# A change to a kernel

A Trainium2 kernel in raw Bass. Each change is traced through the code before it is run; then its result is given, and at the end why.

## The inputs

From the reference program:

~~~python
D_MODEL = 1024
BATCH = 1
SEQ = 2048
DEPTH = 1
DEC_BATCH = 8
DEC_SEQ = 8
PAST_LEN = 16384
PAGE_SIZE = 128
N_MEM = 256
MIX_WIDTH = 2 * D_MODEL
ML_WIDTH = D_MODEL
ML_HEADS = 4
ML_HEAD_DIM = ML_WIDTH // ML_HEADS
CONV_CH = D_MODEL // 2
CONV_K = 3
XA_WIDTH = D_MODEL // 2
XA_HEADS = 4
XA_HEAD_DIM = XA_WIDTH // XA_HEADS
CHUNK = 64
EPS = 1e-6
IN_SIZES = [ML_WIDTH] * 5 + [ML_HEADS, ML_HEADS] + [CONV_CH] * 4 + [XA_WIDTH] * 2
IN_COLS = sum(IN_SIZES)
kernel_name = "hybrid_mlstm_shortconv_memxattn_step"
_drawn_inputs = setup_inputs
def setup_inputs(seed: int = 0) -> dict:
    key = jax.random.key(seed)
    ks = jax.random.split(key, 20)
    nrm = jax.random.normal
    f32 = jnp.float32
    x_prompt = nrm(ks[0], (BATCH, SEQ, D_MODEL), f32)
    x_sample = nrm(ks[1], (DEC_BATCH, DEC_SEQ, D_MODEL), f32)
    state_mlstm_C = 0.05 * nrm(ks[2], (DEPTH, DEC_BATCH, ML_HEADS, ML_HEAD_DIM, ML_HEAD_DIM), f32)
    state_mlstm_n = 0.5 * nrm(ks[3], (DEPTH, DEC_BATCH, ML_HEADS, ML_HEAD_DIM), f32)
    state_mlstm_m = jax.random.uniform(ks[4], (DEPTH, DEC_BATCH, ML_HEADS), f32, 0.0, 4.0)
    state_conv = 0.5 * nrm(ks[5], (DEPTH, DEC_BATCH, CONV_K - 1, CONV_CH), f32)
    cache_mem_k = nrm(ks[6], (DEPTH, DEC_BATCH, N_MEM, XA_HEADS, XA_HEAD_DIM), f32)
    cache_mem_v = nrm(ks[7], (DEPTH, DEC_BATCH, N_MEM, XA_HEADS, XA_HEAD_DIM), f32)
    mem_prompt = nrm(ks[8], (BATCH, N_MEM, D_MODEL), f32)
    g_norm = 1.0 + 0.05 * nrm(ks[9], (DEPTH, D_MODEL), f32)
    w_in = nrm(ks[10], (DEPTH, D_MODEL, IN_COLS), f32) * D_MODEL ** -0.5
    forget_bias = jnp.tile(jnp.linspace(3.0, 6.0, ML_HEADS, dtype=f32), (DEPTH, 1))
    b_if = jnp.concatenate([0.1 * nrm(ks[11], (DEPTH, ML_HEADS), f32),
                            forget_bias + 0.1 * nrm(ks[12], (DEPTH, ML_HEADS), f32)], axis=-1)
    g_head = 1.0 + 0.05 * nrm(ks[13], (DEPTH, ML_WIDTH), f32)
    conv_w = nrm(ks[14], (DEPTH, CONV_K, CONV_CH), f32) * CONV_K ** -0.5
    conv_b = 0.02 * nrm(ks[15], (DEPTH, CONV_CH), f32)
    g_mem = 1.0 + 0.05 * nrm(ks[16], (DEPTH, D_MODEL), f32)
    w_mem_kv = nrm(ks[17], (DEPTH, D_MODEL, 2 * XA_WIDTH), f32) * D_MODEL ** -0.5
    w_out = nrm(ks[18], (DEPTH, MIX_WIDTH, D_MODEL), f32) * MIX_WIDTH ** -0.5
    g_final = 1.0 + 0.05 * nrm(ks[19], (D_MODEL,), f32)
    return {"x_prompt": x_prompt, "x_sample": x_sample,
            "state_mlstm_C": state_mlstm_C, "state_mlstm_n": state_mlstm_n,
            "state_mlstm_m": state_mlstm_m, "state_conv": state_conv,
            "cache_mem_k": cache_mem_k, "cache_mem_v": cache_mem_v,
            "mem_prompt": mem_prompt,
            "g_norm": g_norm, "w_in": w_in, "b_if": b_if, "g_head": g_head,
            "conv_w": conv_w, "conv_b": conv_b, "g_mem": g_mem, "w_mem_kv": w_mem_kv,
            "w_out": w_out, "g_final": g_final}
def setup_inputs(seed=0):
    import zlib
    import numpy as np
    out = dict(_drawn_inputs(seed))
    spreads = {}
    factors = {'g_head': 2.912, 'conv_b': 8.0, 'cache_mem_k': 3.737, 'cache_mem_v': 2.917}
    for name, (base, spread) in spreads.items():
        noise = np.random.default_rng([zlib.crc32(name.encode()), seed]).standard_normal(out[name].shape)
        drawn = base * np.exp(spread * noise) if base else spread * noise
        out[name] = __import__('jax').numpy.asarray(drawn.astype(out[name].dtype))
    for name, factor in factors.items():
        out[name] = (out[name] * factor).astype(out[name].dtype)
    return out
~~~

## The kernel

This version passes the check below. Parts that the changes do not touch are left out, as marked.

~~~python
from contextlib import ExitStack
import concourse.bass as bass
from concourse import mybir
F32 = mybir.dt.float32
F32R = mybir.dt.float32r
ALU = mybir.AluOpType
ACT = mybir.ActivationFunctionType
AX = mybir.AxisListType
P = 128
D = 1024
KD = D // P
T = 2048
# ... lines 13 to 15 left out
NT = T // P
# ... lines 17 to 27 left out
KM = 8
SQ = 32
# ... lines 30 to 37 left out
def wait(eng, sem, value):
    if isinstance(value, int) and value <= 0:
        return
    eng.wait_ge(sem, value)
def layer(nc, x_prompt, x_sample, st_C, st_n, st_m, st_conv, mem_k, mem_v, mem_prompt,
# ... lines 43 to 46 left out
    with ctx:
        S, X, M = (Semaphores(nc, stage) for stage in ("proj", "attend", "recur"))
# ... lines 49 to 53 left out
        w = dict(
            qk=dram("scr_qk", (16, P, TT)), xa=dram("scr_xa", (8, P, TT)), vo=dram("scr_vo", (16, P, TS)), vob=dram("scr_vob", (3, T // SQ, SQ, SQ, SQ)), z=dram("scr_z", (8, P, TT)),
# ... lines 56 to 64 left out
        def overlay(at, name, shape, dt=F32):
# ... lines 66 to 69 left out
        last_y = overlay(0, "last_y", [P, 2, KM, P], F32R)
# ... lines 71 to 76 left out
        yh, yl = (overlay(137216 + 4 * D * i, name, [P, KM, P], F32R) for i, name in enumerate(("out_yh", "out_yl")))
# ... lines 78 to 97 left out
        wmh, wml = sb(ctx, "wm_h", [P, KM, D], F32R), sb(ctx, "wm_l", [P, KM, D], F32R)
# ... lines 99 to 116 left out
PASS = 2 * HALF
# ... lines 118 to 125 left out
    at = a - PASS * s
# ... lines 127 to 150 left out
def pair_weights(w_in, kind, i):
    rows = w_in[0].rearrange("(k p) n -> p k n", p=P)
    if kind in ("u", "cv"):
        first, second = {"u": (1, 2), "cv": (0, 3)}[kind]
        return [(slice(P * j, P * (j + 1)), rows[:, :, COL_CV + a * CC + P * i:COL_CV + a * CC + P * (i + 1)])
                for j, a in enumerate((first, second))]
    at = FIRST_COLUMN[kind] + 2 * P * i
    return [(slice(0, 2 * P), rows[:, :, at:at + 2 * P])]
# ... lines 159 to 166 left out
class Counts:
    def __init__(self):
# ... lines 169 to 173 left out
        for s, kind, i in JOBS:
# ... lines 175 to 184 left out
            if kind == "gate":
# ... lines 186 to 188 left out
                continue
# ... lines 190 to 197 left out
            elif kind in ("u", "cv"):
# ... lines 199 to 211 left out
def project(nc, block, S, X, sb, bank, ident, w, xf, convw, wstage, xh, xl, rows, junk, raw, work, yh, yl, columns, x_prompt, x_sample,
# ... lines 213 to 254 left out
    th = (work[:, 0:PASS], work[:, PASS + 2:2 * PASS + 2])
# ... lines 256 to 270 left out
    def moved(u):
        return sum(1 if x < 2 else len(pieces(0, x - 2)) for x in range(u + 1))
# ... lines 273 to 293 left out
        s, at = q // UNITS_A_PASS, place(q) - after
        return at // EVERY if s < PASSES - 1 and at >= 0 and at % EVERY == 0 and at // EVERY < 6 else None
    def dest(q, n):
        s, kind, i = JOBS[q]
        c = slice(PASS * s, PASS * (s + 1))
        to, at = {"qk": (w["qk"], 2 * i), "z": (w["z"], 2 * i),
                  "qx": (w["xa"], 2 * i), "zx": (w["xa"], 4 + 2 * i), "cv": (w["yc"], i)}[kind]
        return to[at + n, :, c]
    def store_squares(sp, q, n, sem):
        s, kind, i = JOBS[q]
        f, made = 2 * (i % 4) + n, stage[:, CN.pair[q] % 2, n, :]
        groups = (min(T, PASS * (s + 1)) - PASS * s) // SQ
        to = w["vob"][("v", "o", "qk").index(kind), PASS // SQ * s:PASS // SQ * s + groups]
        for b in range(4):
            sp.dma_start(to[:, :, 4 * f + b, :].rearrange("g i j -> i g j"),
                         made[SQ * b:SQ * (b + 1), 0:SQ * groups].rearrange("p (g j) -> p g j", j=SQ)).then_inc(sem, 16)
        if s == PASSES - 1 and kind != "qk":
            sp.dma_start(w["vo"][8 * (kind == "o") + f], made[:, SQ * groups:PASS]).then_inc(sem, 16)
# ... lines 312 to 321 left out
    def tile_pieces(s, i):
        return sum(len(pieces(x + 1, j)) for x in range(s + 1) for j in range(6) if (x, j) <= (s, i))
    @block.sync
    def _(sp):
# ... lines 326 to 358 left out
        def store(q):
# ... lines 360 to 370 left out
            for n in stored_rows(kind)[::-1]:
                if kind in ("z", "zx"):
                    sp.wait_ge(S["post"], CN.posted[q][0] + 2 - n)
                elif kind == "cv":
# ... lines 375 to 385 left out
        def load_x(q):
            i = turned_tile(q, LOADS)
            if i is not None:
# ... lines 389 to 397 left out
                for f in range(4):
                    sp.dma_start(x_squares(n)[SQ * f:SQ * (f + 1)].rearrange("p k (g c) -> p k g c", c=SQ),
                                 rows.rearrange("(g r) (k f c) -> f r k g c", r=SQ, f=4, c=SQ)[f]).then_inc(S["x_squares_loaded"], 16)
        def spread_rate(q):
            i = turned_tile(q, RATES)
            if i is not None:
# ... lines 404 to 408 left out
            if i is not None:
# ... lines 410 to 472 left out
        def conv_weight(q):
            k = (q - G - 1) // 6
            if q > G and (q - G) % 6 == 1 and k < 4:
                wait(sp, S["wc_low"], k)
                sp.dma_start(wstage[:, :], w_out[0, (KM + k) * P:(KM + k + 1) * P, :]).then_inc(S["wstage_loaded"], 16)
# ... lines 478 to 513 left out
    def _(pool):
# ... lines 515 to 546 left out
        def rstd(q):
            i = turned_tile(q, SQUARES)
            if i is None:
# ... lines 550 to 558 left out
            c = slice(i, i + 1)
# ... lines 560 to 582 left out
    def _(pe):
# ... lines 584 to 677 left out
        for q in range(N):
            if JOBS[q][1] == "gate":
# ... lines 680 to 682 left out
                continue
# ... lines 684 to 706 left out
    def _(act):
        def w_high(q, b):
# ... lines 709 to 715 left out
            act.activation(halves(q, b)[0], source(q, b), ACT.Copy).then_inc(S["w_high"], 1)
        def x_high(q, b):
            if first_of_pass(q):
# ... lines 719 to 722 left out
                act.activation(xh[:, b], xf[:, b], ACT.Copy).then_inc(S["x_high"], 1)
        def evacuate(q, i):
# ... lines 725 to 728 left out
            if i in (0, 1, 2, 4):
# ... lines 730 to 735 left out
                act.activation(snap[:, n, :], g if n == 1 else b, ACT.Copy).then_inc(S["snap"], 1)
# ... lines 737 to 745 left out
        def tanh(q, n):
# ... lines 747 to 751 left out
            dst = thc[:, :] if kind == "cv" else th[n]
# ... lines 753 to 770 left out
        def gate_chain(q):
# ... lines 772 to 782 left out
            if at == 24:
                act.wait_ge(S["columns_turned"], 1)
                for n, name in enumerate(("gc", "wsc", "emc")):
                    act.activation(columns[name][:, :, :], bank[6][:, n * R96:n * R96 + H * NT].rearrange("p (h c) -> p h c", h=H),
                                   ACT.Copy).then_inc(S["columns_made"], 1)
                act.wait_ge(S["gate_set"], 7)
                for j in range(4):
                    rows = slice(32 * j, 32 * j + DT)
                    act.activation(columns["sg"][rows], bank[7][rows, 0:24].rearrange("p (n i h) -> p n i h", n=3, i=2),
                                   ACT.Copy).then_inc(S["columns_made"], 1)
        def small_back(q):
            if q == 3:
                act.wait_ge(S["small_turned"], 1)
                act.activation(small[:, :], bank[7][:, 0:88], ACT.Copy).then_inc(S["small_ready"], 1)
                act.activation(work[:, 2104:2112], bank[7][:, 0:8], ACT.Copy).then_inc(S["small_ready"], 1)
            if q == G + 19:
                act.wait_ge(S["states_turned"], 1)
                act.activation(crow, bank[7][0:72, 0:P], ACT.Copy).then_inc(S["crow_ready"], 1)
        def conv_weight(q):
            at = q - G - 4
            if at >= 0 and at % 6 == 0 and at // 6 < 4:
                k = at // 6
                act.wait_ge(S["wstage_loaded"], 16 * (k + 1))
                act.activation(wch[:, k, :], wstage[:, :], ACT.Copy).then_inc(S["wc_high"], 1)
        def square_tile(q):
            i = turned_tile(q, SQUARES)
            if i is None:
# ... lines 810 to 822 left out
        def square_rows(u):
            n, c = row_count(u), slice(u, u + 1)
# ... lines 825 to 829 left out
        def first_high(b):
# ... lines 831 to 835 left out
            act.activation(xh[:, b], xf[:, b], ACT.Copy).then_inc(S["x_high"], 1)
# ... lines 837 to 846 left out
        def memory_out(q, i):
            if q == 0 and i == 3:
                act.wait_ge(S["wkv_used"], KD)
                act.wait_ge(S["rstd_ready"], 2)
                for n in range(4):
                    act.activation(kvs[:, n, :], bank[4 + n][:, :], ACT.Copy, scale=rs1[:, n // 2:n // 2 + 1]).then_inc(S["kv_copied"], 1)
# ... lines 853 to 858 left out
            if q == 1 and i == 0:
                for st in range(2):
                    act.wait_ge(S["key_turned"], st + 1)
                    act.activation(mkT[:, :, st * P:(st + 1) * P], bank[4 + st].ap().rearrange("p (h s) -> p h s", h=H),
                                   ACT.Copy).then_inc(S["mkT_ready"], 1)
                act.wait_ge(S["mkT_ready"], 2)
                act.dma_start(w["mkT"], mkT).then_inc(S["mkT_stored"], 16)
        def next_stage(q, i):
            if q != N - 1:
                return
            if i == 1:
                act.wait_ge(X["first_inputs"], 48)
                act.activation(yh[:, 0:4, :], yc0, ACT.Copy).then_inc(X["cv_high"], 1)
# ... lines 872 to 896 left out
    def _(dve):
# ... lines 898 to 923 left out
        def gated(q, n):
# ... lines 925 to 927 left out
            dve.scalar_tensor_tensor(c, th[n], 1.0, c, ALU.add, ALU.mult).then_inc(S["post"], 1)
# ... lines 929 to 1053 left out
        def turn_squares(q):
            i = turned_tile(q, TURNS)
            if i is None:
# ... lines 1057 to 1065 left out
        def scale_rows(q, kh):
            i = turned_tile(q, SCALES)
            if i is None:
# ... lines 1069 to 1081 left out
        def norm_rows(u):
            n, c = row_count(u), slice(u, u + 1)
# ... lines 1084 to 1175 left out
def load_gates(sp, w, br, t, sem):
    c = slice(t * P, (t + 1) * P)
    sp.dma_start(br[t % 2][:, 0, :, :], w["negr"][:, c].partition_broadcast(P)).then_inc(sem, 16)
    sp.dma_start(br[t % 2][:, 1, :, :], w["a"][:, c].partition_broadcast(P)).then_inc(sem, 16)
def load_squares(sp, w, n, tile, t, sem):
    g = P // SQ
# ... lines 1182 to 1184 left out
def attend(nc, block, before, S, overlay, bank, w, ident, raw, work, convw, area, nT, mask, smask, kv, late_w, res, yh, yl, wmh, wml, gh,
# ... lines 1186 to 1216 left out
    at = {job: n for n, job in enumerate(jobs)}
# ... lines 1218 to 1228 left out
    def cols(t):
        return slice(t * P, t * P + width(t))
# ... lines 1231 to 1233 left out
    def _(sp):
# ... lines 1235 to 1264 left out
        for t in range(NT):
# ... lines 1266 to 1268 left out
            for n in range(2):
                k = 2 * (t - WM_FIRST) + n
                if 0 <= k < KM:
# ... lines 1272 to 1278 left out
            if t == WM_FIRST + KM // 2:
# ... lines 1280 to 1304 left out
    def _(pe):
# ... lines 1306 to 1337 left out
        def weigh_values(n):
            kind, t = jobs[n]
            pe.wait_ge(S["pT_ready"], 2 * n + 2)
            wait(pe, S["xa_gated"], sum(k == "t" for k, _ in jobs[:n]))
            wait(pe, S["s_pv_copied"], sum(k == "s" for k, _ in jobs[:n]))
# ... lines 1343 to 1370 left out
        def out_conv(t, halves=(0, 1)):
            pe.wait_ge(S["cv_split"], t + 1)
            for k in range(4):
                for n in halves:
                    if k == 0:
                        wait(pe, S["res_added"], 2 * (t - 1) + n + 1)
                    out, c = bank[OUT[n]][:, :], slice(512 * n, 512 * (n + 1))
# ... lines 1378 to 1383 left out
        def out_xa(t):
            pe.wait_ge(S["xa_split"], t + 1)
            for n in range(2):
                for k in range(4, KM):
                    if t == 0 and n == 0:
                        pe.wait_ge(S["wx_low"], k - 3)
                    out, c = bank[OUT[n]][:, :], slice(512 * n, 512 * (n + 1))
                    pe.matmul(out, yh[:, k, :], wxh[k][:, c], start=False, stop=False)
                    pe.matmul(out, yh[:, k, :], wxl[k][:, c], start=False, stop=False)
                    m = pe.matmul(out, yl[:, k, :], wxh[k][:, c], start=False, stop=(k == KM - 1))
# ... lines 1394 to 1427 left out
    def _(act):
        def wx_high(k):
            act.wait_ge(S[f"wx_loaded{(k - 4) // 2}"], 32)
            act.activation(wxh[k], late_weights(raw)[:, k - 4, :], ACT.Copy).then_inc(S["wx_high"], 1)
        def conv_high(t):
            if t < TILES:
                wait(act, S[f"yc_loaded{t % 2}"], 16 * ((t + 1) // 2))
                wait(act, S["cv_used"], t)
                act.activation(yh[:, 0:4, 0:width(t)], yc[t % 2][:, :, 0:width(t)], ACT.Copy).then_inc(S["cv_high"], 1)
        def xa_high(t):
# ... lines 1438 to 1442 left out
            act.activation(yh[:, 4:8, 0:width(t)], xst[:, :, :] if t < NT else sy[:, :, :], ACT.Copy).then_inc(S["xa_high"], 1)
# ... lines 1444 to 1451 left out
        def p_back(n):
            wait(act, S["pv_summed"], sum(k == "t" for k, _ in jobs[:n]))
            wait(act, S["s_pv_summed"], sum(k == "s" for k, _ in jobs[:n]))
            for i in range(2):
                act.wait_ge(S["p_turned"], 2 * n + i + 1)
                act.activation(pT[:, 2 * i:2 * i + 2, :, :],
                               bank[TURN[i]].ap().rearrange("p (h s t) -> p h s t", h=2, s=2), ACT.Copy).then_inc(S["pT_ready"], 1)
        def load_keys(b):
# ... lines 1460 to 1463 left out
            for j in range(4):
                act.dma_start(ksq[SQ * j:SQ * (j + 1), b % 4, :].rearrange("p (h i c) -> p h i c", h=H, c=SQ),
                              mem_k[0, b, :, :, SQ * j:SQ * (j + 1)].rearrange("(i r) h c -> r h i c", r=SQ)
                              ).then_inc(S[f"s_K_loaded{b % 4}"], 16)
        def wm_high(k):
            if 0 <= k < KM:
# ... lines 1470 to 1472 left out
                act.activation(wmh[:, k, :], wst[k % 2], ACT.Copy, scale=gh[:, k:k + 1]).then_inc(S["wm_high"], 1)
# ... lines 1474 to 1484 left out
        for t in range(TILES):
# ... lines 1486 to 1494 left out
            for n in todo:
# ... lines 1496 to 1498 left out
                else:
# ... lines 1500 to 1502 left out
                    act.activation(pvs.rearrange("p j e -> p (j e)"), bank[PV][:, :], ACT.Copy).then_inc(S["s_pv_copied"], 1)
            if t == 0:
                load_keys(0)
                act.wait_ge(S["s_n_turned"], 1)
                act.activation(nT[:, :, :], bank[SPARE][:, 0:2 * DB * H].rearrange("p (d r) -> p d r", d=2),
                               ACT.Copy).then_inc(S["s_n_copied"], 1)
    @block.vector
    def _(dve):
# ... lines 1511 to 1516 left out
        def wm_low(k):
            if 0 <= k < KM:
# ... lines 1519 to 1526 left out
        def turn_keys(b):
            if not 0 <= b < DB:
                return
            dve.wait_ge(S[f"s_K_loaded{b % 4}"], 64 * (b // 4 + 1))
            dve.transpose(KT[:, b, :, :].rearrange("p h s -> p (h s)"), ksq[:, b % 4, :]).then_inc(S["s_KT_ready"], 1)
# ... lines 1532 to 1559 left out
        def gate_samples(i):
            dve.wait_ge(S["s_pv_turned"], i + 1)
            for j in range(4):
                c = slice((4 * i + j) * DT, (4 * i + j + 1) * DT)
                dve.scalar_tensor_tensor(sy[:, :, c], bank[SPARE].ap().rearrange("p (j h x) -> p j h x", j=4, h=H)[:, j, :, 0:DT],
                                         0.5, sxa[:, 4:8, c], ALU.mult, ALU.mult).then_inc(S["s_gated"], 1)
        def add(t):
            r = slice(0, width(t))
            dve.wait_ge(S[f"x_loaded{t % 2}"], 16 * (t // 2 + 1))
            for n in range(2):
                c = slice(512 * n, 512 * (n + 1))
# ... lines 1571 to 1583 left out
        for t in range(TILES):
# ... lines 1585 to 1593 left out
            turn_keys(t - 2)
# ... lines 1595 to 1616 left out
def front_of(t):
    return t // 2 if t % 2 == 0 and t // 2 < UNITS else None
def back_of(t):
    return t // 2 if t > 0 and t % 2 == 1 and t // 2 < UNITS else None
def recur(nc, block, before, S, overlay, bank, w, ident, raw, last_y, work, wide, syhl, area, nT, mask, smask, columns, late_w, res, yh, yl,
# ... lines 1622 to 1626 left out
    SQUARES_FROM = 2
# ... lines 1628 to 1630 left out
    th = [th0, wide[:, 0:1024]]
    qs = wide[:, 1024:2048].rearrange("p (f t) -> p f t", f=8)
    kw = [a.rearrange("p (h d) -> p h d", h=H) for a in (wide[:, 2048:3072], overlay(22560, "m_kw1", [P, D])[:, :])]
    kb = overlay(18464, "m_kb", [P, D])
# ... lines 1635 to 1643 left out
    sy = work[:, 1024:1536].rearrange("p (f t) -> p f t", f=8)
    nrow = work[0:DB * H, 1536:1792]
    skw = work[:, 1792:2048].rearrange("p (d x) -> p d x", d=2)
    oss, oms, osl = work[:, 2064:2081], work[:, 2081:2098], work[:, 2098:2102]
    so, gf = overlay(8224, "m_s_o", [P, 2, HD]), overlay(10272, "m_gf", [P, D])
    acc = (overlay(46080, "m_acc0", [P, D]), overlay(50176, "m_acc1", [P, D]), overlay(14368, "m_acc2", [P, D]))
    few = overlay(32768, "m_few", [P, 64])
    half, den, rden, ssq, msq, rinv, coef = (few[:, H * i:H * (i + 1)] for i in range(7))
    sden, srden, sssq, smsq, srinv, scoef = (few[:, 28 + i:29 + i] for i in range(6))
    ones_of, ors = few[:, 34:38], few[:, 38:38 + TILES]
    skp = overlay(33024, "m_s_kp", [P, 2, 2, P])
    sv = overlay(35584, "m_s_v", [P, 2, HE])
    sgc, swsc, semc = (columns["sg"][:, n] for n in range(3))
    syh, syl = syhl[:, :, 0, :], syhl[:, :, 1, :]
# ... lines 1658 to 1667 stand in the diff
        return 8 * t + units_before(t)
    def units_before(t):
        return sum(back_of(x) is not None for x in range(t))
    def unit_loads(u):
        if u == 0:
            return S["first_unit_loaded"], 16 * UNIT_LOADS
        return S[f"unit_loaded{u % 2}"], 16 * UNIT_LOADS * ((u + 1) // 2)
    def states_loaded(u):
        return S[f"states_loaded{u % 2}"], 32 * (u // 2 + 1)
    def load_states(dma, u):
        (i, h), p = unit(u), u % 2
        for d in range(2):
            at = slice(d * P, (d + 1) * P)
            dma.dma_start(sC[p][:, :, d, 0:HD], st_C[0, 4 * i:4 * i + 4, h, at, :].rearrange("b p e -> p b e")).then_inc(states_loaded(u)[0], 16)
    def load_vo(dma, u, parts):
        i, h = unit(u)
        cs = slice(SG * i, SG * (i + 1))
# ... lines 1685 to 1687 left out
    def load_keys(dma, u):
        (i, h), p = unit(u), u % 2
        c = slice(T + SG * i, T + SG * (i + 1))
# ... lines 1691 to 1693 left out
    def load_rest(dma, u):
        (i, h), p = unit(u), u % 2
        c, sem = slice(T + SG * i, T + SG * (i + 1)), unit_loads(u)[0]
# ... lines 1697 to 1712 left out
    def _(sp):
        def early(t):
            if t >= NT:
                return
            p, c = t % 2, slice(t * P, (t + 1) * P)
            if t >= 2:
                sp.wait_ge(S["st_summed"], t - 1)
                wait(sp, S["qs_ready"], 4 * (t - 2))
                sp.dma_start(qk[:, p, :, :], w["qk"][:, :, c].rearrange("f p t -> p f t")).then_inc(S[f"qk_loaded{p}"], 16)
                sp.wait_ge(S["nm_ready"], t - 1)
            if t >= 2:
                load_gates(sp, w, br, t, S[f"br_loaded{p}"])
        def values(t):
            if 0 < t < NT:
                sp.wait_ge(S["v_ready"], 2 * t)
                load_squares(sp, w, 0, vo[:, 0, :], t, S["v_loaded"])
        def out_gates(t):
            if 0 < t < NT:
                sp.wait_ge(S["o_turned"], t)
                load_squares(sp, w, 1, vo[:, 1, :], t, S["o_loaded"])
# ... lines 1733 to 1738 stand in the diff
                sp.wait_ge(S["y_split"], 2 * t)
                load_rows(sp, w, "z", z, t, S["z_loaded"])
        def residual(s):
            if s < TILES:
                p, t = s % ACC, s
                wait(sp, S[f"y_stored{p}"], 16 * (s // ACC))
                sp.dma_start(acc[p][:, :], w["acc"][t * P:(t + 1) * P, :]).then_inc(S[f"acc_loaded{p}"], 16)
        def store_unit(u):
            (i, h), p = unit(u), u % 2
            sp.wait_ge(S["s_C_updated"], 4 * (u + 1))
            for d in range(2):
                at = slice(d * P, (d + 1) * P)
                sp.dma_start(C_sample[0, 4 * i:4 * i + 4, h, at, :].rearrange("b p e -> p b e"),
                             sC[p][:, :, d, 0:HD]).then_inc(S[f"s_stored{p}"], 16)
# ... lines 1753 to 1785 left out
        for t in range(NT):
# ... lines 1787 to 1789 left out
            if back_of(t - 1) is not None:
                store_unit(back_of(t - 1))
# ... lines 1792 to 1798 left out
            if back_of(t - 1) is not None:
                load_unit(sp, back_of(t - 1) + 2)
# ... lines 1801 to 1807 left out
        for n in range(2):
            c = slice(512 * n, 512 * (n + 1))
# ... lines 1810 to 1815 left out
    def _(pool):
# ... lines 1817 to 1847 left out
            n = out.shape[1]
            pool.tensor_tensor(out, ms, half[:, 0:n], ALU.pow).then_inc(S[done], 1)
        def out_norm(t):
            power("out_squared", t + 1, oss[:, t:t + 1], oms[:, t:t + 1], ors[:, t:t + 1], 1.0 / D, "out_rstd")
        def half_norm(t, squared, begun, mean, done):
            pool.wait_ge(S[squared], 1)
            pool.tensor_scalar(oms[:, t:t + 1], oss[:, t:t + 1], 1.0 / D, EPS, ALU.mult, ALU.add).then_inc(S[begun], 1)
            pool.wait_ge(S[mean], 1)
            pool.tensor_tensor(ors[:, t:t + 1], osl[:, 2 * (NT - t) + 1:2 * (NT - t) + 2], half[:, 0:1], ALU.pow).then_inc(S[done], 1)
        ahead(0)
        pool.wait_ge(before["acc_stored0"], 16 * 8)
        pool.wait_ge(S["nm_ready"], 1)
        pool.memset(res[TS:P, 0, :], 0.0).then_inc(S["rows_cleared"], 1)
        pool.wait_ge(S["rows_cleared"], 1)
        pool.wait_ge(before["cv_used"], TILES)
# ... lines 1863 to 1868 stand in the diff
                power("s_squared", back_of(t) + 1, sssq[:, :], smsq[:, :], srinv[:, :], 0.25 / HD, "s_rinv_ready")
            if front_of(t) is not None:
# ... lines 1871 to 1876 stand in the diff
    @block.tensor
    def _(pe):
        def turn_keys(t):
            p = t % 2
            if t == 0:
                pe.wait_ge(before["qk_loaded"], 32)
                pe.wait_ge(before["exp_ready"], 4 * (NT + 2))
                pe.wait_ge(before["pT_ready"], 2 * (NT + 2))
            wait(pe, S["t1_ready"], 4 * t)
            wait(pe, S["den_ready"], t)
            wait(pe, S["s_C_updated"], 4 * units_before(t))
            for i in range(8):
                m = pe.transpose(bank[1 + i // 4][:, (i % 4) * P:(i % 4 + 1) * P], qk[:, p, 8 + i, :], ident[:, :])
                if i % 4 == 3:
                    m.then_inc(S["k_turned"], 1)
# ... lines 1892 to 1898 left out
                    m = pe.matmul(bank[0][:, h * P:(h + 1) * P], qk[:, p, 8 + 2 * h + d, :], qk[:, p, 2 * h + d, :],
                                  start=(d == 0), stop=(d == 1))
            m.then_inc(S["st_summed"], 1)
        def numerators(t):
            p = t % 2
            pe.wait_ge(S["v_ready"], 2 * t + 2)
            pe.wait_ge(S["sw_ready"], t + 1)
            if t == 0:
                pe.wait_ge(S["ones"], 2)
            if t >= SQUARES_FROM:
                pe.wait_ge(S["t1_ready"], 4 * t)
                pe.wait_ge(S["den_ready"], t)
                wait(pe, S["s_C_updated"], 4 * units_before(t))
            for h in range(H):
# ... lines 1913 to 1920 stand in the diff
                    for d in range(2):
                        pe.matmul(num, qs[:, 2 * h + d, :], C[:, h, d, :], start=(d == 0), stop=False)
                pe.matmul(num, sw[:, h, :], v1[p][:, h, :], start=(t == 0), stop=True).then_inc(S["num_summed"], 1)
        def update(t, j):
            wait(pe, S["C_updated"], updates_before(t) + j - 1)
            if j == 1:
                wait(pe, S["s_y_out"], 2 * units_before(t))
                if back_of(t) is not None:
                    pe.wait_ge(S["s_t1_ready"], back_of(t) + 1)
                    pe.wait_ge(S["s_den_copied"], back_of(t) + 1)
            out = bank[DC[j % 2]][:, 0:HE]
            if j < 8:
                h, d = j // 2, j % 2
                if d == 0:
# ... lines 1935 to 1941 left out
        def unit_update(t, u):
            pe.wait_ge(S["t1_ready"], 4 * t + 4)
            pe.wait_ge(S["den_ready"], t + 1)
            for d in range(2):
                for b in range(4):
                    r = slice(32 * b, 32 * b + 32)
# ... lines 1948 to 1950 left out
        def out_part(s, g):
            t, n, k = s, g // KM, g % KM
# ... lines 1953 to 1955 left out
            if k == 0:
                if s:
                    pe.wait_ge(S["res_added"], 2 * (s - 1) + n + 1)
                else:
                    pe.wait_ge(before["res_added"], LAST_X - 1 + n)
                    pe.wait_ge(before["wm_low"], KM)
            out, c = bank[OUT[n]][:, :], slice(512 * n, 512 * (n + 1))
            pe.matmul(out, h[:, k, :], wmh[:, k, c], start=(k == 0), stop=False)
            pe.matmul(out, h[:, k, :], wml[:, k, c], start=False, stop=False)
            m = pe.matmul(out, l[:, k, :], wmh[:, k, c], start=False, stop=(k == KM - 1))
            if k == KM - 1:
                m.then_inc(S["out_summed"], 1)
        def out_samples():
            pe.wait_ge(S["s_y_split"], 1)
            for n in range(2):
                for k in range(KM):
                    y, c = syhl[:, k, :, :].rearrange("p a t -> p (a t)"), slice(512 * n, 512 * (n + 1))
                    pe.matmul(bank[SOUT[n]][:, :], y, wmh[:, k, c], start=(k == 0), stop=False)
                    m = pe.matmul(bank[SOUT[n]][:, :], y, wml[:, k, c], start=False, stop=(k == KM - 1))
# ... lines 1975 to 1980 left out
        def last_group(g):
# ... lines 1982 to 1984 left out
            out, c = bank[OUT[n]][:, :], slice(512 * n, 512 * (n + 1))
# ... lines 1986 to 1996 left out
        def turn_y(t):
            pe.wait_ge(S["y_ready"], 4 * t + 4)
            wait(pe, S["s_C_updated"], 4 * units_before(min(t + 1, NT - 1)))
            if front_of(t) is not None:
                pe.wait_ge(S["s_vo_ready"], front_of(t) + 1)
            for i in range(8):
                m = pe.transpose(bank[3 + i // 4][:, (i % 4) * P:(i % 4 + 1) * P],
                                 th[t % 2][:, i * P:(i + 1) * P], ident[:, :])
                if i % 4 == 3:
                    m.then_inc(S["y_turned"], 1)
# ... lines 2007 to 2045 left out
        turn_keys(0)
# ... lines 2047 to 2049 left out
        for t in range(NT):
            numerators(t)
            u = back_of(t)
            parts = list(range(16)) if t else []
            if u is not None:
# ... lines 2055 to 2059 left out
                if t == NT - 1:
                    out_part(t - 1, 8)
                    out_part(t - 1, 9)
                    turn_y(t)
                    out_part(t - 1, 10)
                    out_part(t - 1, 11)
                    pe.wait_ge(S["y_gated"], 2 * t + 2)
                unit_update(t, u)
                for g in range(12 if t == NT - 1 else 8, 16):
                    out_part(t - 1, g)
            else:
                for j in range(8):
                    update(t, j)
                    if j == 6 and front_of(t) is not None:
                        unit_turn_vo(front_of(t))
                    for g in parts[2 * j:2 * j + 2]:
                        out_part(t - 1, g)
                    if t == 0 and j < 4:
                        last_group(4 + j)
            if t + 1 < NT:
                if t + 1 < SQUARES_FROM:
                    turn_keys(t + 1)
                scores(t + 1)
            if u is not None:
# ... lines 2084 to 2090 stand in the diff
            if g == 7:
                turn_n()
                out_samples()
            if g == 9:
                fold_samples(0)
            if g == 10:
                fold_samples(1)
    @block.scalar
    def _(act):
        def weights(t):
            if t >= NT:
                return
            act.wait_ge(S["nm_ready"], t + 1)
            for h in range(H):
                act.activation(nm[:, h, :], nm[:, h, :], ACT.Exp, bias=gc[:, h, t:t + 1]).then_inc(S["w_ready"], 1)
        def keys(t):
            if t >= NT:
                return
            if t >= SQUARES_FROM:
                act.wait_ge(S["keys_turned"], t - SQUARES_FROM + 1)
                for h in range(H):
                    act.activation(kw[t % 2][:, h, :], kw[t % 2][:, h, :], ACT.Copy, scale=wsc[:, h, t:t + 1]).then_inc(S["kw_ready"], 1)
# ... lines 2113 to 2115 left out
            for h in range(H):
                act.wait_ge(S["k_turned"], 2 * t + h // 2 + 1)
                act.activation(kw[t % 2][:, h, :], bank[1 + h // 2][:, (h % 2) * HD:(h % 2 + 1) * HD], ACT.Copy,
                               scale=wsc[:, h, t:t + 1]).then_inc(S["kw_ready"], 1)
        def squares(t):
# ... lines 2121 to 2123 left out
            for h in range(H):
                act.wait_ge(S["t1_ready"], 4 * t + h + 1)
                wait(act, S["squares_ready"], 4 * t + h)
                act.activation(th[1 - p][:, 0:HD], th[p][:, h * HD:(h + 1) * HD], ACT.Square,
                               scale=rden[:, h:h + 1], accum_out=ssq[:, h:h + 1]).then_inc(S["squares_ready"], 1)
        def out_square(s):
            act.wait_ge(S["res_added"], 2 * s + 2)
            wait(act, S["out_squared"], s)
            act.activation(th[1 - s % 2], acc[s % ACC][:, :], ACT.Square, accum_out=oss[:, s:s + 1]).then_inc(S["out_squared"], 1)
# ... lines 2133 to 2137 left out
        def unit_vo_back(u):
            p = u % 2
            act.wait_ge(S["s_vo_turned"], u + 1)
            if u == 0:
                act.wait_ge(before["out_summed"], LAST_X)
            wait(act, S["s_y_turned"], u - 1)
            act.activation(sv[:, p, 0:HD], bank[3][:, 0:HD], ACT.Copy).then_inc(S["s_v_ready"], 1)
            act.activation(so[:, p, :], bank[3][:, HD:2 * HD], ACT.Tanh, scale=0.5).then_inc(S["s_vo_ready"], 1)
        def y_high(t):
            if t == 0:
                act.wait_ge(before["out_summed"], LAST_X)
            elif t < NT - 1:
                act.wait_ge(S["out_summed"], 2 * t)
            else:
                act.wait_ge(S["qs_ready"], 4 * (NT - 2))
                act.wait_ge(S["st_summed"], NT - 1)
# ... lines 2154 to 2159 stand in the diff
        def unit_front(u):
            (i, h), p = unit(u), u % 2
            if u == 0:
                act.wait_ge(S["s_gates_loaded"], 16)
            act.wait_ge(S["s_nm_ready"], u + 1)
            wait(act, S["s_sw_ready"], u)
            act.activation(sW[:, :], snm[:, :], ACT.Exp, bias=sgc[:, i, h:h + 1]).then_inc(S["s_w_ready"], 1)
            act.wait_ge(S["s_front"], u + 1)
            act.activation(skw[:, :, :], bank[SPARE][:, 0:2 * P].rearrange("p (d x) -> p d x", d=2), ACT.Copy,
                           scale=swsc[:, i, h:h + 1]).then_inc(S["s_kw_ready"], 1)
        def unit_square(u):
            act.wait_ge(S["s_den_ready"], u + 1)
            act.wait_ge(S["s_t1_ready"], u + 1)
            wait(act, S["s_rinv_ready"], u)
            act.wait_ge(S["squares_ready"], 4 * (2 * u + 2))
            act.activation(th[0][:, 0:HD], so[:, u % 2, :], ACT.Square, scale=srden[:, :],
# ... lines 2176 to 2178 left out
        gates(0)
        for t in range(NT):
            u = back_of(t)
            weights(t + 1)
            if t >= 2:
                out_square(t - 2)
                act.wait_ge(S["out_squared"], t - 1)
            squares(t)
            if u is not None:
                unit_square(u)
                act.wait_ge(S["s_squared"], u + 1)
            else:
                act.wait_ge(S["squares_ready"], 4 * t + 4)
            gates(t + 1)
# ... lines 2193 to 2198 stand in the diff
            if t >= 2:
                store(t - 2)
        out_square(NT - 2)
        act.wait_ge(S["s_y_out"], 2 * UNITS)
        act.activation(syh, sy, ACT.Copy).then_inc(S["s_y_high"], 1)
        act.wait_ge(S["s_n_back"], 1)
        act.activation(nrow[:, :], bank[SPARE][:DB * H, 0:HD], ACT.Copy).then_inc(S["s_n_out"], 1)
        store(NT - 2)
        def last_square(n):
            act.wait_ge(S["res_added"], 2 * (NT - 1) + n + 1)
            to = (oss[:, NT - 1:NT], osl[:, 2:3])[n]
            act.activation(th[0][:, 512 * n:512 * (n + 1)], acc[(NT - 1) % ACC][:, 512 * n:512 * (n + 1)], ACT.Square,
                           accum_out=to).then_inc(S["last_squared"], 1)
        last_square(0)
        for n in range(2):
            act.wait_ge(S["s_folded"], n + 1)
            to = (oss[0:TS, NT:TILES], osl[0:TS, 0:1])[n]
            act.activation(th[1][0:TS, 512 * n:512 * (n + 1)], bank[FOLD[n]][0:TS, :], ACT.Square,
                           accum_out=to).then_inc(S["s_out_squared"], 1)
        last_square(1)
        for n in range(2):
            c = slice(512 * n, 512 * (n + 1))
# ... lines 2221 to 2225 left out
    def _(dve):
# ... lines 2227 to 2243 left out
        def last_add(n):
# ... lines 2245 to 2247 left out
            c = slice(512 * n, 512 * (n + 1))
# ... lines 2249 to 2257 left out
        def add(s, halves=(0, 1)):
            dve.wait_ge(S[f"acc_loaded{s % ACC}"], 16 * (s // ACC + 1))
            for n in halves:
                c = slice(512 * n, 512 * (n + 1))
                dve.wait_ge(S["out_summed"], 2 * s + n + 1)
                dve.tensor_tensor(acc[s % ACC][:, c], acc[s % ACC][:, c], bank[OUT[n]][:, :], ALU.add).then_inc(S["res_added"], 1)
        def add_samples():
            dve.wait_ge(S[f"acc_loaded{NT % ACC}"], 16 * (NT // ACC + 1))
            for n in range(2):
                c = slice(512 * n, 512 * (n + 1))
                dve.wait_ge(S["s_out_summed"], n + 1)
                dve.tensor_tensor(acc[NT % ACC][:, c], acc[NT % ACC][:, c], bank[SOUT[n]][:, :], ALU.add).then_inc(S["s_res_added"], 1)
        def half_mean(t, squared, begun, mean):
            at = 2 * (NT - t)
            dve.wait_ge(S[begun], 1)
            dve.wait_ge(S[squared], 2)
            dve.scalar_tensor_tensor(osl[:, at + 1:at + 2], osl[:, at:at + 1], 1.0 / D, oms[:, t:t + 1], ALU.mult,
                                     ALU.add).then_inc(S[mean], 1)
        def final_norm(s):
            if s == 0:
                dve.wait_ge(S["gf_loaded"], 16)
            dve.wait_ge(S["out_rstd"], s + 1)
            dve.scalar_tensor_tensor(acc[s % ACC][:, :], acc[s % ACC][:, :], ors[:, s:s + 1], gf[:, :],
# ... lines 2281 to 2289 stand in the diff
            for i in range(2):
                dve.wait_ge(S["y_high"], 2 * t + i + 1)
                high, low = (a[:, 4 * i:4 * i + 4, :] for a in split_y(t))
                dve.tensor_tensor(low, z[:, 4 * i:4 * i + 4, :], high.bitcast(F32), ALU.subtract).then_inc(S["y_split"], 1)
        def turn_v(t, a):
            if t >= NT:
                return
            if t == 0:
                dve.wait_ge(before["wm_low"], KM)
            dve.wait_ge(S["v_loaded"], 16 * (t + 1))
            wait(dve, S["dC_summed"], updates_before(t - 2) + 8 if t >= 2 else 0)
            dve.transpose(v1[t % 2][:, 2 * a:2 * a + 2, 0:HD],
                          vo[:, 0, 512 * a:512 * (a + 1)].rearrange("p (h e) -> p h e", h=2)).then_inc(S["v_ready"], 1)
        def turn_keys(t):
            if not SQUARES_FROM <= t < NT:
                return
            dve.wait_ge(S["kb_loaded"], 16 * (t - SQUARES_FROM + 1))
            dve.wait_ge(S["dC_summed"], updates_before(t - 2) + 8)
            dve.transpose(kw[t % 2], kb[:, :].rearrange("p (h d) -> p h d", h=H)).then_inc(S["keys_turned"], 1)
        def turn_o(t):
            if t >= NT:
                return
# ... lines 2312 to 2318 stand in the diff
            dve.wait_ge(S["o_turned"], t + 1)
            for h in range(H):
                dve.wait_ge(S["num_summed"], 4 * t + h + 1)
                ch.step(dve.tensor_copy(den[:, h:h + 1], bank[1 + h][:, HD:HE]))
                o = th[p][:, h * HD:(h + 1) * HD]
                dve.scalar_tensor_tensor(o, o, 1.0, bank[1 + h][:, 0:HD], ALU.add, ALU.mult).then_inc(S["t1_ready"], 1)
            ch.sync()
            wait(dve, S["squares_ready"], 4 * t)
            ch.step(dve.scalar_tensor_tensor(rden[:, :], den[:, :], -1.0, den[:, :], ALU.mult, ALU.max))
            ch.sync()
            ch.step(dve.tensor_tensor(den[:, :], rden[:, :], emc[:, :, t], ALU.max))
            ch.sync()
            dve.reciprocal(rden[:, :], den[:, :]).then_inc(S["den_ready"], 1)
        def update(t, j):
            dve.wait_ge(S["dC_summed"], updates_before(t) + j + 1)
            if j == 8:
                (i, h), p = unit(back_of(t)), back_of(t) % 2
# ... lines 2336 to 2338 left out
                dve.tensor_tensor(n_of(back_of(t)), n, bank[DC[0]][:, 0:8].rearrange("p (d b) -> p b d", d=2),
                                  ALU.add).then_inc(S["C_updated"], 1)
                return
            c, decay = C[:, j // 2, j % 2, :], wcb[:, (j // 2) * NT + t:(j // 2) * NT + t + 1]
            if t == 0:
                dve.tensor_copy(c, bank[DC[j % 2]][:, 0:HE]).then_inc(S["C_updated"], 1)
                return
            dve.scalar_tensor_tensor(c, c, decay, bank[DC[j % 2]][:, 0:HE], ALU.mult, ALU.add).then_inc(S["C_updated"], 1)
        def second_half(t):
            p = t % 2
            dve.wait_ge(S["rinv_ready"], t + 1)
            dve.wait_ge(S["den_ready"], t + 1)
            ch.step(dve.scalar_tensor_tensor(coef[:, :], rden[:, :], 0.25, rinv[:, :], ALU.mult, ALU.mult))
            ch.sync()
            dve.wait_ge(S["t1_ready"], 4 * t + 4)
# ... lines 2354 to 2359 stand in the diff
        def unit_update(u):
            (i, h), p = unit(u), u % 2
            dve.wait_ge(S["s_dC_summed"], u + 1)
            for b in range(4):
                c = sC[p][:, b, :, 0:HD]
                dve.scalar_tensor_tensor(c, c, swcb[:, h, 4 * i + b:4 * i + b + 1],
                                         bank[1 + b].ap().rearrange("p (d e) -> p d e", d=2), ALU.mult,
                                         ALU.add).then_inc(S["s_C_updated"], 1)
        def unit_weights(u):
            dve.wait_ge(*unit_loads(u))
            dve.tensor_copy(sC[u % 2][:, :, :, HD], n_of(u)).then_inc(S["s_n_set"], 1)
            dve.wait_ge(S["s_kw_ready"], u + 1)
            dve.wait_ge(S["s_w_ready"], u + 1)
            wait(dve, S["s_num_summed"], u)
            dve.scalar_tensor_tensor(ssw[:, :], bank[SPARE][:, 2 * P:2 * P + SG], K_SCALE, sW[:, :],
# ... lines 2375 to 2388 left out
        def unit_second_half(u):
            p = u % 2
            dve.wait_ge(S["s_rinv_ready"], u + 1)
# ... lines 2392 to 2402 left out
                                  sz[:, u % 2, d, :].rearrange("p (j t) -> p j t", j=4), ALU.mult).then_inc(S["s_y_out"], 1)
        turn_v(0, 0)
        turn_v(0, 1)
        score_weights(0)
        turn_o(0)
        dve.wait_ge(before["s_n_copied"], 1)
        for t in range(NT):
            u = back_of(t)
            if t >= 2:
                add(t - 2)
            first_half(t)
            if u is not None:
                unit_first_half(u)
            for j in range(8):
# ... lines 2417 to 2429 stand in the diff
                y_gate(t)
                y_low(t)
                unit_second_half(u)
                unit_update(u)
                add(t - 1, (1,))
                unit_y_gate(u)
                break
            if u is not None:
                update(t, 8)
                unit_update(u)
                unit_second_half(u)
            turn_o(t + 1)
            score_weights(t + 1)
            if front_of(t) is not None:
                unit_weights(front_of(t))
            if u is not None:
# ... lines 2446 to 2451 left out
        final_norm(NT - 2)
# ... lines 2453 to 2456 left out
        for n in range(2):
            c = slice(512 * n, 512 * (n + 1))
# ... lines 2459 to 2462 left out
        dve.wait_ge(S["out_rstd"], NT)
        for n in range(2):
            c = slice(512 * n, 512 * (n + 1))
# ... lines 2466 to 2483 left out
~~~

## The check

Each version is built for the chip and then run in the instruction-level simulator with its race detector on. The run must end, and the outputs must be finite and agree with the reference within bounds. A version can fail by a data race, a semaphore race, a deadlock, NaN or inf, wrong values, a read of memory that it has not written, or a refusal by the build. The simulator fills memory that was never written with NaN and refuses most reads of bytes that still belong to an earlier tile.

## Change 1, to the kernel above

~~~diff
--- before.py
+++ after.py
@@ -1658,10 +1658,18 @@
     fold = kb[:, 0:TS]
     late_h, late_l = late_w
     LAST_X = 2 * TILES
+    ysq = kb[:, :].rearrange("p (k f t) -> p k f t", f=4, t=SQ)
+    IN_BLOCKS = range(1, NT - 1)
+    BLOCKS = [(a, f) for a in range(4) for f in range(4)]
+    ACT_MOVES, POOL_MOVES = BLOCKS[:8], BLOCKS[8:]
     OUT, SPARE, DC = (6, 7), 5, (0, 5)
     SOUT, FOLD = (1, 2), (3, 4)
     def unit(u):
         return u // 4, u % 4
+    def y_moved(t, a, f):
+        return th[t % 2].rearrange("p (k x) -> p k x", k=KM)[SQ * f:SQ * (f + 1), :, SQ * a:SQ * (a + 1)]
+    def turned_by_pe(t):
+        return 2 * sum(x not in IN_BLOCKS for x in range(t))
     def split_y(t):
         return (last_y[:, 0], last_y[:, 1]) if t == NT - 1 else (yh[:, :, :], yl[:, :, :])
     def updates_before(t):
@@ -1733,6 +1741,8 @@
         def key_squares(t):
             if SQUARES_FROM <= t < NT:
                 wait(sp, S["keys_turned"], t - SQUARES_FROM)
+                wait(sp, S["y_moved"], len(ACT_MOVES) * (t - SQUARES_FROM))
+                wait(sp, S["y_carried"], len(POOL_MOVES) * (t - SQUARES_FROM))
                 load_squares(sp, w, 2, kb[:, :], t, S["kb_loaded"])
         def gates(t):
             if 0 < t < NT:
@@ -1863,6 +1873,8 @@
         pool.wait_ge(before["qk_loaded"], 32)
         pool.wait_ge(S["set"], 3)
         for t in range(NT):
+            if t - 1 in IN_BLOCKS:
+                pool.wait_ge(S["y_carried"], len(POOL_MOVES) * (t - 1))
             ahead(t + 1)
             power("squares_ready", 4 * t + 4, ssq[:, :], msq[:, :], rinv[:, :], 0.25 / HD, "rinv_ready")
             if back_of(t) is not None:
@@ -1871,6 +1883,11 @@
                 ahead_unit(front_of(t))
             if t >= 2:
                 out_norm(t - 2)
+            if t in IN_BLOCKS:
+                pool.wait_ge(S["y_squared"], t)
+                pool.wait_ge(*((S["out_rstd"], t - 1) if t >= 2 else (S["s_rinv_ready"], back_of(t) + 1)))
+                for a, f in POOL_MOVES:
+                    pool.tensor_copy(y_moved(t, a, f), ysq[SQ * a:SQ * (a + 1), :, f, :]).then_inc(S["y_carried"], 1)
         out_norm(NT - 2)
         half_norm(NT, "s_out_squared", "s_out_begun", "s_out_mean", "s_out_rstd")
         half_norm(NT - 1, "last_squared", "last_begun", "last_mean", "out_rstd")
@@ -1913,8 +1930,10 @@
                 if h < 2:
                     if t < SQUARES_FROM:
                         pe.wait_ge(S["kw_ready"], 4 * t + 2 * h + 2)
-                else:
-                    wait(pe, S["y_gated"], 2 * (t - 1) + h - 1)
+                elif t == 1:
+                    pe.wait_ge(S["y_gated"], h - 1)
+                elif h == 2:
+                    wait(pe, S["s_vo_ready"], sum(front_of(x) is not None for x in range(t)))
                 num = bank[1 + h][:, 0:HE]
                 if t:
                     pe.wait_ge(S["qs_ready"], 4 * (t - 1) + h + 1)
@@ -2084,7 +2103,7 @@
                 unit_turn_y(t, u)
             if front_of(t) is not None:
                 unit_front(t, front_of(t))
-            if t < NT - 1:
+            if t < NT - 1 and t not in IN_BLOCKS:
                 turn_y(t)
         for g in range(16):
             out_part(NT - 1, g)
@@ -2154,6 +2173,10 @@
             for i in range(2):
                 act.wait_ge(S["y_gated"], 2 * t + i + 1)
                 act.activation(split_y(t)[0][:, 4 * i:4 * i + 4, :], z[:, 4 * i:4 * i + 4, :], ACT.Copy).then_inc(S["y_high"], 1)
+        def y_moves(t):
+            act.wait_ge(S["y_squared"], t)
+            for a, f in ACT_MOVES:
+                act.activation(y_moved(t, a, f), ysq[SQ * a:SQ * (a + 1), :, f, :], ACT.Copy).then_inc(S["y_moved"], 1)
         def store(s):
             act.wait_ge(S["out_ready"], s + 1)
             act.dma_start(tile_rows(y_prompt[0], s), acc[s % ACC][:, :]).then_inc(S[f"y_stored{s % ACC}"], 16)
@@ -2193,6 +2216,8 @@
             if front_of(t) is not None:
                 unit_vo_back(front_of(t))
             keys(t + 1)
+            if t in IN_BLOCKS:
+                y_moves(t)
             if front_of(t) is not None:
                 unit_front(front_of(t))
             y_high(t)
@@ -2281,9 +2306,17 @@
                                      ALU.mult, ALU.mult).then_inc(S["out_ready"], 1)
         def y_gate(t):
             dve.wait_ge(S["z_loaded"], 16 * (t + 1))
+            if t in IN_BLOCKS:
+                dve.wait_ge(S["y_moved"], len(ACT_MOVES) * t)
+                dve.wait_ge(S["y_carried"], len(POOL_MOVES) * t)
+                for i in range(2):
+                    zi, c = z[:, 4 * i:4 * i + 4, :], slice(512 * i, 512 * (i + 1))
+                    dve.tensor_tensor(zi, th[t % 2][:, c].rearrange("p (f t) -> p f t", f=4), zi,
+                                      ALU.mult).then_inc(S["y_gated"], 1)
+                return
             for i in range(2):
                 zi = z[:, 4 * i:4 * i + 4, :]
-                dve.wait_ge(S["y_turned"], 2 * t + i + 1)
+                dve.wait_ge(S["y_turned"], turned_by_pe(t) + i + 1)
                 dve.tensor_tensor(zi, bank[3 + i].ap().rearrange("p (f t) -> p f t", f=4), zi,
                                   ALU.mult).then_inc(S["y_gated"], 1)
         def y_low(t):
@@ -2312,7 +2345,7 @@
             dve.wait_ge(S["th_ready"], t + 1)
             wait(dve, S["squares_ready"], 4 * t)
             wait(dve, S["s_squared"], units_before(t))
-            wait(dve, S["y_turned"], 2 * (t - 1))
+            wait(dve, S["y_gated"], 2 * (t - 1))
             dve.transpose(th[t % 2], vo[:, 1, :]).then_inc(S["o_turned"], 1)
         def first_half(t):
             p = t % 2
@@ -2354,6 +2387,9 @@
             for h in range(H):
                 y = th[p][:, h * HD:(h + 1) * HD]
                 dve.tensor_scalar(y, y, coef[:, h:h + 1], None, ALU.mult).then_inc(S["y_ready"], 1)
+        def turn_y(t):
+            dve.wait_ge(S["y_ready"], 4 * t + 4)
+            dve.transpose(kb[:, :], th[t % 2]).then_inc(S["y_squared"], 1)
         def n_of(u):
             i, h = unit(u)
             return nT.ap().rearrange("p d (b h) -> p b d h", h=H)[:, 4 * i:4 * i + 4, :, h]
@@ -2417,13 +2453,23 @@
                 update(t, j)
                 if j in (1, 3):
                     turn_v(t + 1, j // 2)
+                if t in IN_BLOCKS:
+                    if j == 5:
+                        turn_keys(t + 1)
+                        second_half(t)
+                    if j == 6:
+                        turn_y(t)
+                    if j == 7 and t >= 2:
+                        final_norm(t - 2)
+                    continue
                 if j == 6:
                     turn_keys(t + 1)
                 if j == 5 and t >= 2:
                     final_norm(t - 2)
                 if j in (4, 5) and t == 0:
                     last_add(j - 4)
-            second_half(t)
+            if t not in IN_BLOCKS:
+                second_half(t)
             if t == NT - 1:
                 update(t, 8)
                 add(t - 1, (0,))
~~~

### Trace

1. Hunks in order.
- Names: `ysq` views `kb` (bytes 18464 to 22560); `IN_BLOCKS` is 1..14; 16 blocks, 8 for ACT (a=0,1) and 8 for Pool (a=2,3); `y_moved`, `turned_by_pe`.
- SP `key_squares`: two more waits, `y_moved` and `y_carried`.
- Pool loop: a wait on `y_carried` at the top; eight copies `kb` to `th[t % 2]` at the end.
- PE numerators: waits on banks 3 and 4 change.
- PE loop: `turn_y(t)` only for t=0 here (t=15 has its own call).
- ACT: `y_moves` between `keys(t + 1)` and `unit_front`.
- DVE `y_gate`: reads `th` instead of banks 3 and 4 for 1..14; PE counts rebased.
- DVE `turn_o`: waits on `y_gated` instead of `y_turned`.
- DVE `turn_y`: `th` to `kb`, increments `y_squared`.
- DVE loop: `turn_keys` and `second_half` at j=5, `turn_y` at j=6, `final_norm` at j=7.

2. Is the permutation right? DVE transposes 32×32 blocks independently. So `kb[32a+i, 128k+32f+j]` holds y of token 32a+j, feature 128k+32f+i. The source `ysq[SQ*a:SQ*(a+1), :, f, :]` goes to partitions 32f.., columns 128k+32a... Result: partition 32f+i, column 128k+32a+j, the value of feature 128k+32f+i at token 32a+j. That is the layout PE gave. All 16 (a,f) pairs are covered, so every byte of `th` is rewritten. `y_gate` slices 512i as 4 k-blocks of 128, matching z's `4*i:4*i+4`.

3. Operands. The moves are [32, 8, 32] fp32 in SBUF on both sides, with starts at 0/32/64/96 and one row per partition step. Pool touches no PSUM. Source and destination start partitions differ; the Trainium skill states no rule against that for a single-input copy. The two SBUF inputs of the new gate both start at partition 0, so the quadrant hang does not arise. `th[0]` is passed bare to instructions already; the line that defines `th0` is left out, while its neighbour `wide[:, 0:1024]` suggests a slice. `kb[:, :]` is a fully defined view.

4. Who owns `kb` in a middle trip, t=5? `turn_keys(6)` waits `kb_loaded` 16·5 and reads `kb` at j=5. `turn_y(5)` then waits `y_ready` 24, whose increments come from instructions issued after `turn_keys`. DVE is strict FIFO and those increments belong to later completed instructions, so the read precedes the overwrite. The movers wait `y_squared` 5. The load of keys 7 waits `keys_turned` 5, `y_moved` 8·5 and `y_carried` 8·5, exactly the moves of t=1..5. First trip: keys 2 wait for 0 moves, and `turn_y(1)` follows them. Last: keys 15 wait for 8·13, then `turn_y(14)` follows `turn_keys(15)`. The key reload and the y square alternate without overlap.

5. Does anything else write `th[t % 2]` during the moves? At t, `out_square(t - 2)` and `squares(t)` use `th[(t-1)%2]` as scratch. The preceding ACT item, `y_high(t - 1)`, waited `y_gated` 2(t-1)+2, which now comes after the direct read of `th`. `unit_square` writes `th[0]` at odd t, while the moves go to `th[1]`. `turn_o(t + 1)` writes `th[(t+1)%2]` and waits `y_gated` 2t, covering `y_gate(t - 1)`, itself after both movers' counts 8(t-1). `squares(t)`, which reads `th[t%2]`, finishes before `rinv_ready` t+1, hence before `second_half`. Each reader has an increment ahead of the next writer.

6. PSUM: what went with the removed PE turn? Its waits were `y_ready`, `s_C_updated` 4·units_before(t+1), and `s_vo_ready`. Numerators for t≥2 wait `t1_ready` 4t, `den_ready` t and `s_C_updated` 4·units_before(t), covering the DVE readers of banks 1..4. The ACT reader of bank 3 is `unit_vo_back`; h==2 waits `s_vo_ready` over range(t): t=2 gives 1, t=3 gives 2, t=15 gives 8. Bank 4 has no ACT vo reader in `unit_vo_back`. At t=1 the waits are `y_gated` 1 and 2 as before, and `turn_y(0)` had waited for vo of unit 0. `unit_update` on banks 1..4 at odd t follows numerators(t) and `t1_ready` 4t+4. Different engines on one bank are kept apart throughout.

7. Counts on `y_turned`: PE gives 2 at t=0 and 2 at t=15. `turned_by_pe(15)` is 2, so the waits are 3 and 4; at t=0 they are 1 and 2. `y_gated` keeps two increments per t, so PE's `2 * t + 2` at t=15 and ACT's waits hold. Printed code has no other waiter on the old `y_turned` count; the opening lines of ACT `squares` are left out.

8. Can the new order deadlock? Trip t=6. DVE at j=5 needs `rinv_ready` 7, from Pool after ACT `squares(6)`, which needs `add(4)`, already issued by DVE. Pool reaches that after `y_carried` 8·5 and `ahead(7)`. ACT then passes `gates(7)` and `unit_vo_back(3)`; the latter needs PE at j=6, which needs `C_updated` through update 5, issued before `second_half`. `keys(7)` needs `keys_turned` 6, issued at j=5. `y_moves(6)` needs `turn_y` at j=6. Pool's moves need `out_rstd` 5 from its own `out_norm(4)`. `final_norm(4)` at j=7 needs the same, and ACT `store(4)` comes later. DVE's `unit_weights(3)` needs ACT `unit_front`, which follows `y_moves`, whose input is already issued. No cycle there.

9. Odd trip t=1: Pool's guard is `s_rinv_ready` 1, produced before it. `s_squared` comes from ACT before `y_moves`; DVE's `unit_second_half` follows its `turn_y`. Pool at t=15 waits `y_carried` 112, all issued at t≤14.

10. SP: `key_squares(x)` now waits for the moves of x-2, which lie behind ACT `gates(x-1)`. A hang would need SP to place it before loads for x-1. The call order in SP's loop is left out. The old wait `keys_turned` x-2 was already a trip-(x-2) event, later than the `o_turned` x-1 needed by `out_gates(x - 1)`, so nothing printed shows such an order.

11. `fold = kb[:, 0:TS]` also shares `kb`. Its write is left out. A write by DVE after `y_gate(14)` would be covered by the counts 112; nothing printed shows an earlier one. Three semaphores are added; the total cannot be formed.

12. `turn_keys(t + 1)` one step earlier writes `kw[(t+1)%2]`, guarded by `dC_summed` of t-1. `second_half` keeps its own waits and `ch.sync()`. Neither move loses an ordering.

13. Weighing: no printed line gives a fault. The riskiest new access is `turn_y` writing `kb` between key loads, closed by `wait(sp, S["y_moved"], ...)` with its `y_carried` twin and by `turn_keys` preceding it on DVE. The hidden SP order and the `fold` write remain as residual risk of a hang or a race. The forecast is a pass.

Verdict before the run: it passes the check (chance of passing: 76 in 100).

### Result

The version passed the check. It also gave the right result on a Trainium2 chip.

## Why change 1 passed

A near version failed with a data race:

~~~text
RaceCondition: Serialization hazard (Pool instruction with Q7 core 0 reading SBUF partitions 64-79 then Pool instruction with Q7 core 4 reading SBUF partitions 64-79): the earlier instruction is Pool instruction #571 and engine Pool is only synchronized with Pool instructions through #567 when the current instruction issues; two Q7 cores both reading, or both writing, the same 16 SBUF partitions at the same time can corrupt data and hang the Pool engine (seen on trn2 hardware). Make the Pool engine wait for the earlier instruction's completion before it issues the current one.
Earlier instruction:
[cut]
~~~

From that version to this one:

~~~diff
--- before.py
+++ after.py
@@ -1667,6 +1667,4 @@
     def unit(u):
         return u // 4, u % 4
-    def y_blocks(t):
-        return len(BLOCKS) * len(range(IN_BLOCKS.start, t))
     def y_moved(t, a, f):
         return th[t % 2].rearrange("p (k x) -> p k x", k=KM)[SQ * f:SQ * (f + 1), :, SQ * a:SQ * (a + 1)]
@@ -1744,5 +1742,6 @@
             if SQUARES_FROM <= t < NT:
                 wait(sp, S["keys_turned"], t - SQUARES_FROM)
-                wait(sp, S["y_moved"], y_blocks(t - 1))
+                wait(sp, S["y_moved"], len(ACT_MOVES) * (t - SQUARES_FROM))
+                wait(sp, S["y_carried"], len(POOL_MOVES) * (t - SQUARES_FROM))
                 load_squares(sp, w, 2, kb[:, :], t, S["kb_loaded"])
         def gates(t):
@@ -1875,4 +1874,6 @@
         pool.wait_ge(S["set"], 3)
         for t in range(NT):
+            if t - 1 in IN_BLOCKS:
+                pool.wait_ge(S["y_carried"], len(POOL_MOVES) * (t - 1))
             ahead(t + 1)
             power("squares_ready", 4 * t + 4, ssq[:, :], msq[:, :], rinv[:, :], 0.25 / HD, "rinv_ready")
@@ -1887,5 +1888,5 @@
                 pool.wait_ge(*((S["out_rstd"], t - 1) if t >= 2 else (S["s_rinv_ready"], back_of(t) + 1)))
                 for a, f in POOL_MOVES:
-                    pool.tensor_copy(y_moved(t, a, f), ysq[SQ * a:SQ * (a + 1), :, f, :]).then_inc(S["y_moved"], 1)
+                    pool.tensor_copy(y_moved(t, a, f), ysq[SQ * a:SQ * (a + 1), :, f, :]).then_inc(S["y_carried"], 1)
         out_norm(NT - 2)
         half_norm(NT, "s_out_squared", "s_out_begun", "s_out_mean", "s_out_rstd")
@@ -2307,5 +2308,6 @@
             dve.wait_ge(S["z_loaded"], 16 * (t + 1))
             if t in IN_BLOCKS:
-                dve.wait_ge(S["y_moved"], y_blocks(t + 1))
+                dve.wait_ge(S["y_moved"], len(ACT_MOVES) * t)
+                dve.wait_ge(S["y_carried"], len(POOL_MOVES) * t)
                 for i in range(2):
                     zi, c = z[:, 4 * i:4 * i + 4, :], slice(512 * i, 512 * (i + 1))
~~~

The easiest place to break was Pool against itself. The eight `POOL_MOVES` read `ysq` from start partition 64 or 96. Cores are counted from the operand's start, so core 0 reads partitions 64-79 when a=2; an instruction starting at 0 reads them with core 4. The message states the rule: two Q7 cores both reading, or both writing, the same 16 partitions at once can corrupt data and hang Pool. The Trainium skill's GPSIMD page adds that consecutive Pool instructions are no barrier between cores.

This version closes it on leaving the moves with `pool.wait_ge(S["y_carried"], len(POOL_MOVES) * (t - 1))`, placed before `ahead(t + 1)`: at trip t exactly the moves of trips 1 to t-1. Before the moves, the `out_rstd` / `s_rinv_ready` wait stands in both versions.

The near version had no wait at the loop top and was synchronized only through #567 at the hazard. #571 is likely an a=2 move, and the later one likely belongs to `ahead` or `power`; the message names neither. There ACT and Pool both incremented `y_moved`; the split to `y_carried` lets Pool wait on its own eight per trip, and `key_squares` and `y_gate` wait on both counts.

The trace in hindsight. No step decided the outcome on the real risk: the trace never raised core-to-core overlap on Pool. Steps 8 and 9 cite `y_carried` 8·5 and 112, correctly counted, but only for deadlock. Step 13 calls "`turn_y` writing `kb` between key loads" the riskiest access; the near run shows it was Pool's reads at start 64 followed by another Pool instruction.

Step 8's "through update 5" is off: PE `update(t, 6)` waits for `updates_before(t)` + 5, which is updates j=0 to 4.

Steps 7, 10 and 11 rested on left-out lines (ACT `squares`, SP order, the `fold` write). The pass shows no hang or race from them in the simulator, and the chip run gave the right result.

To carry over. When a change adds Pool instructions whose operands start at a partition other than 0, work out which Q7 core touches each 16-partition group, and find Pool's wait for completion both before those instructions and before the next one that reaches the same group with another core.
